# A change to a kernel

A Trainium2 kernel in raw Bass. Each change is traced through the code before it is run; then its result is given, and at the end why.

## The inputs

From the reference program:

~~~python
D_MODEL = 1024
BATCH = 1
SEQ = 512
DEPTH = 2
EPS = 1e-6
RWKV_HEADS = 8
RWKV_HEAD_DIM = 64
RWKV_DIM = RWKV_HEADS * RWKV_HEAD_DIM
DECAY_LORA = 64
AAA_LORA = 64
GATE_LORA = 160
RWKV_IN = 3 * RWKV_DIM + DECAY_LORA + AAA_LORA + GATE_LORA
GN_EPS = 64e-5
MLA_HEADS = 4
MLA_NOPE = 64
MLA_ROPE = 32
MLA_QK = MLA_NOPE + MLA_ROPE
MLA_V = 64
MLA_DIM = MLA_HEADS * MLA_V
Q_LORA = 192
KV_LORA = 128
MLA_IN = Q_LORA + KV_LORA + MLA_ROPE
ROPE_THETA = 10000.0
Q_BLOCK = 128
GMLP_GROUPS = 4
GMLP_GROUP_DIM = 64
GMLP_DIM = GMLP_GROUPS * GMLP_GROUP_DIM
CHUNK = 128
GMLP_IN = 2 * GMLP_DIM
N_IN = RWKV_IN + MLA_IN + GMLP_IN
D_MIX = RWKV_DIM + MLA_DIM + GMLP_DIM
MEM_TOKENS = 256
MEM_HEADS = 4
MEM_HEAD_DIM = 64
MEM_DIM = MEM_HEADS * MEM_HEAD_DIM
N_GROUPS = 4
EXPERTS_PER_GROUP = 8
N_EXPERTS = N_GROUPS * EXPERTS_PER_GROUP
TOP_K = 2
D_EXPERT = 512
MOE_BLOCK = 128
kernel_name = 'hybrid_rwkv7_mla_gmlp_memxattn_hmoe'
~~~

The reference program's inputs, by name, type and shape:

~~~text
x: float32 [1, 512, 1024]
mem: float32 [1, 256, 1024]
positions: int32 [1, 512]
norm_mix_g: float32 [2, 1024]
w_in: float32 [2, 1024, 2688]
shift_mu: float32 [2, 1824]
rwkv_w0: float32 [2, 512]
rwkv_w_up: float32 [2, 64, 512]
rwkv_a0: float32 [2, 512]
rwkv_a_up: float32 [2, 64, 512]
rwkv_g_up: float32 [2, 160, 512]
rwkv_k_k: float32 [2, 512]
rwkv_k_a: float32 [2, 512]
rwkv_r_k: float32 [2, 8, 64]
rwkv_ln_g: float32 [2, 512]
rwkv_ln_b: float32 [2, 512]
mla_q_norm_g: float32 [2, 192]
mla_w_uq: float32 [2, 192, 384]
mla_kv_norm_g: float32 [2, 128]
mla_w_ukv: float32 [2, 128, 512]
mla_q_g: float32 [2, 96]
mla_k_g: float32 [2, 96]
gmlp_v_norm_g: float32 [2, 256]
gmlp_ws: float32 [2, 4, 128, 128]
gmlp_b: float32 [2, 4, 128]
w_out: float32 [2, 1024, 1024]
mem_norm_g: float32 [1024]
mem_w_kv: float32 [1024, 512]
mem_k_g: float32 [64]
norm_mem_g: float32 [2, 1024]
mem_w_q: float32 [2, 1024, 256]
mem_q_g: float32 [2, 64]
mem_w_o: float32 [2, 256, 1024]
norm_ffn_g: float32 [2, 1024]
moe_w_group: float32 [2, 1024, 4]
moe_b_group: float32 [2, 4]
moe_w_expert: float32 [2, 1024, 32]
moe_b_expert: float32 [2, 32]
moe_w1: float32 [2, 32, 1024, 512]
moe_w3: float32 [2, 32, 1024, 512]
moe_w2: float32 [2, 32, 512, 1024]
~~~

## The kernel

This version passes the check below. Parts that the changes do not touch are left out, as marked.

~~~python
import numpy as np
import concourse.bass as bass
from concourse import mybir
from contextlib import ExitStack
F32 = mybir.dt.float32
I32 = mybir.dt.int32
ALU = mybir.AluOpType
ACT = mybir.ActivationFunctionType
AX = mybir.AxisListType.X
P = 128
DEPTH, SEQ, D = 2, 512, 1024
NT = SEQ // P
KD = D // P
MEM = 256
RC = 4
RH, RN = 8, 64
HEADS = 4
QK, NOPE, HALF = 96, 64, 16
NG, NE, EPG = 4, 32, 8
DE = 512
HM = DE // P
CAP = 64
# ... lines 23 to 44 left out
        self.sem, self.n = sem, 0
# ... lines 46 to 51 left out
def build(nc, xT_d, memT_d, pos_d, inv_d, colp_d, memcol_d, w_in_d, lora_d, gup_d, gup2_d, wuq_d, wukv_d, wsT_d,
          gb_d, w_out_d, wkv_d, wm_d, wr_d, br_d, we_d, out_d):
    ctx = ExitStack()
    with ctx:
        ys_d = nc.dram_tensor("expert_rows", (NE * CAP, D), F32, kind="Internal").ap()
        def sb(name, shape, dt=F32):
            return ctx.enter_context(nc.sbuf_tensor(name, shape, dt))
        stage = []
        held = [ExitStack()]
        def sem(name):
            stage.append(held[0].enter_context(nc.semaphore(name)))
            return stage[-1]
# ... lines 64 to 76 left out
        s_yg1 = [ctx.enter_context(nc.semaphore(f"first_rows_gathered{i}")) for i in range(NT)]
        s_yg2 = [ctx.enter_context(nc.semaphore(f"second_rows_gathered{i}")) for i in range(NT)]
# ... lines 79 to 84 left out
        B = [ctx.enter_context(nc.psum_tensor(f"bank{i}", [P, 512], F32)) for i in range(8)]
        xT = sb("xT", [P, KD, SEQ])
        hT = sb("hT", [P, KD, SEQ])
        ring = sb("ring", [P, 6, 4096])
        arena = sb("arena", [P, 10880])
        ident = sb("ident", [P, P])
        ones_mean = sb("ones_mean", [P, P])
        ones = sb("ones", [P, P])
        head_sum = sb("head_sum", [P, P])
        head_mean = sb("head_mean", [P, P])
        before = sb("before", [P, P])
# ... lines 96 to 104 left out
        epsc = sb("epsc", [P, 3])
# ... lines 106 to 114 left out
        memKT = sb("memKT", [P, 2, MEM])
# ... lines 116 to 136 left out
        def col(name, i=0):
            return colp[:, COLS[name] + i:COLS[name] + i + 1]
        def keep_busy(bank, n, w):
            for _ in range(n):
                nc.tensor.matmul(bank[:, 0:w], ident[:, :], mask4[:, 0:w // P, :], start=True, stop=True)
        s_par = layer_sem("params_loaded")
        s_sq, s_sqd = layer_sem("squares"), layer_sem("squares_summed")
        s_rt, s_h = layer_sem("norm_root"), layer_sem("h_ready")
        s_rr, s_rb = layer_sem("norm_factors"), layer_sem("norm_factors_spread")
# ... lines 146 to 152 left out
        rs4 = small[:, 624:628]
        def norm_squares(eng, n0, sqb, grown=None):
            for k in range(KD):
# ... lines 156 to 159 left out
                eng.activation(sqb[:, k % 2, :], xT[:, k, :], ACT.Square).then_inc(s_sq, 1)
            eng.activation(small[:, 628:629], epsc[:, 0:1], ACT.Sqrt)
# ... lines 162 to 168 left out
        def norm_mean(eng, n0, acc):
            eng.wait_ge(s_sqd, n0 * KD)
            for i in range(NT):
                last = nc.tensor.matmul(B[7][:, i:i + 1], acc[:, i * P:(i + 1) * P], ones_mean[:, 0:1],
                                        start=True, stop=True)
            last.then_inc(s_nm, 1)
        def norm_root(eng, n0):
# ... lines 176 to 190 stand in the diff
        def head_sums(bank, j, src, weight):
            return nc.tensor.matmul(bank[:, 2 * j:2 * j + 2], src, weight.rearrange("p (e n) -> p e n", e=2)
                                    [:, :, 0], start=True, stop=True)
        head_give = ring[:, 5, 1536:2048].rearrange("p (c n) -> p c n", c=RC)
        def heads_summed(bank, src):
            for c in range(RC):
                for i in range(NT):
                    last = nc.tensor.matmul(bank[32 * i:32 * i + 32, 0:P], head_pick[:, c, :],
                                            src[:, c, i * P:(i + 1) * P], start=c == 0, stop=c == RC - 1)
            return last
        def heads_given(bank, c, src):
            return nc.tensor.matmul(bank[:, :], head_give[:, c, :], src, start=True, stop=True)
        def root_by_tile(eng, out, src):
            for i in range(NT):
                rows = slice(32 * i, 32 * i + 32)
                last = eng.activation(out[rows, i * P:(i + 1) * P], src[rows, :], ACT.Sqrt)
            return last
        def head_spread(out, src):
            for e in range(2):
                last = nc.tensor.matmul(out[RN * e:RN * (e + 1), :], src[:, e:e + 1].to_broadcast([P, RN]),
# ... lines 211 to 216 stand in the diff
        def load_w_in(eng, lay, units):
            for c in units:
                c0, w = UNIT_AT[c], UNIT_W[c]
                eng.dma_start(ins_flat[c], w_in_d[lay, :, KD * c0:KD * (c0 + w)].rearrange("a p n -> p (a n)")
                              ).then_inc(s_win[c], 16)
        def load_columns(eng, lay):
            eng.dma_start(colp[:, :], colp_d[lay].rearrange("a p n -> p (a n)")).then_inc(s_col, 16)
        def token_squares(eng, i, done, means):
            if i >= 2:
                eng.wait_ge(means, i - 1)
            eng.activation(sqx[i % 2], xT[:, :, i * P:(i + 1) * P], ACT.Square).then_inc(done, 1)
# ... lines 228 to 239 stand in the diff
                    eng.indirect_dma_start(out=yg[k][i], out_offset=None, in_=ys_d,
                                           in_offset=bass.IndirectOffsetOnAxis(ap=slots_i[k][:, i:i + 1],
                                                                               axis=0)).then_inc((s_yg1, s_yg2)[k][i], 16)
        def combine_scale(eng, i, done):
            eng.wait_ge(s_yg1[i], 16 * done)
            eng.activation(yg[0][i], yg[0][i], ACT.Copy, scale=gate1[:, i:i + 1]).then_inc(s_cs, 1)
        def combine_pair(eng, i, done):
            eng.wait_ge(s_cs, i + 1)
            eng.wait_ge(s_yg2[i], 16 * done)
# ... lines 249 to 258 left out
        def combine_add(eng, i):
            eng.wait_ge(s_cf, i + 1)
            for half in range(2):
                x = xT[:, 4 * half:4 * half + 4, i * P:(i + 1) * P]
                eng.tensor_tensor(x, x, B[2 * i + half][:, :].rearrange("p (k t) -> p k t", k=4),
                                  ALU.add).then_inc(s_ca, 1)
        def combine_adds(eng, done):
            for i in range(NT):
# ... lines 267 to 272 stand in the diff
        s_vc = sem("dve_order")
        s_ac = sem("act_order")
        s_gp = sem("pool_order")
        s_done = sem("setup_done")
        s_msq = sem("mem_squares")
        s_mms = sem("mem_mean")
        s_mrt = sem("mem_root")
        s_mh = sem("mem_normed")
        s_mkv = sem("mem_kv")
        s_mev = sem("mem_kv_copied")
        s_mk2 = sem("mem_k_mean")
        vch, ach, gch = Chain(s_vc), Chain(s_ac), Chain(s_gp)
        s_im, s_ix, s_ik = sem("memory_loaded"), sem("x_loaded"), sem("w_kv_loaded")
        s_xsq, s_xms = sem("x_squares"), sem("x_means")
        memx = arena[:, 0:2048].rearrange("p (k t) -> p k t", k=KD)
        memh = arena[:, 2048:4096].rearrange("p (k t) -> p k t", k=KD)
        wkv = arena[:, 4096:8192].rearrange("p (k n) -> p k n", k=KD)
        msq = ring_view(5, 2048, 512).rearrange("p (c t) -> p c t", c=2)
        ksq = ring_view(5, 2560, 512).rearrange("p (c t) -> p c t", c=2)
        krs = ring_view(5, 3072, 512).rearrange("p (c t) -> p c t", c=2)
        memcol = small[:, 600:609]
        with nc.Block() as block:
            @block.sync
            def _(eng):
# ... lines 297 to 299 left out
                eng.dma_start(memcol, memcol_d).then_inc(s_in, 16)
                eng.dma_start(xT[:, :, :], xT_d).then_inc(s_ix, 16)
                load_columns(eng, slice(0, 1))
                eng.dma_start(wkv, wkv_d).then_inc(s_ik, 16)
# ... lines 304 to 361 left out
            def _(eng):
# ... lines 363 to 384 left out
                eng.wait_ge(s_mrt, 1)
                rs = small[:, 256:512]
                v(eng.reciprocal(rs, rs))
                for k in range(KD):
# ... lines 389 to 400 stand in the diff
                eng.wait_ge(s_im, 16)
                eng.wait_ge(s_gc, 1)
                for k in range(KD):
                    if k >= 2:
                        eng.wait_ge(s_mms, k - 1)
                    eng.activation(msq[:, k % 2, :], memx[:, k, :], ACT.Square).then_inc(s_msq, 1)
                eng.wait_ge(s_mms, KD)
                eng.activation(small[:, 256:512], B[0][:, 0:MEM], ACT.Sqrt, bias=epsc[:, 0:1]).then_inc(s_mrt, 1)
# ... lines 409 to 427 stand in the diff
                for k in range(KD):
                    eng.wait_ge(s_msq, k + 1)
# ... lines 430 to 442 stand in the diff
                    for k in range(KD):
                        last = nc.tensor.matmul(B[2 + i][:, 0:MEM], memh[:, k, i * P:(i + 1) * P],
                                                wkv[:, k, MEM:2 * MEM], start=k == 0, stop=k == KD - 1)
                    last.then_inc(s_mkv, 1)
# ... lines 447 to 453 stand in the diff
        vch, ach, gch = Chain(s_vc), Chain(s_ac), Chain(s_gp)
        for layer in range(DEPTH):
            lay = slice(layer, layer + 1)
            for chain in (vch, ach, gch):
                chain.n = 0
            if layer:
# ... lines 460 to 465 stand in the diff
            shd = nrm_acc
            dest = {12: lora, 13: gd, 14: t14, 15: cq2, 16: ckv, 17: uT[:, 0, :], 18: uT[:, 1, :]}
# ... lines 468 to 496 left out
            with nc.Block() as block:
                @block.sync
# ... lines 499 to 506 stand in the diff
                    eng.dma_start(wuq[:, :, :], wuq_d[lay].rearrange("a p k n -> p (a k) n")).then_inc(s_par, 16)
                    eng.dma_start(wukv[:, :], wukv_d[lay].rearrange("a p n -> p (a n)")).then_inc(s_par, 16)
                    eng.dma_start(wr[:, :, :], wr_d[lay].rearrange("a p k n -> p (a k) n")).then_inc(s_par, 16)
                    eng.dma_start(brb[:, :], br_d[lay].broadcast_to([P, NG + NE])).then_inc(s_par, 16)
                    eng.wait_ge(s_par, 16 * NPAR)
                @block.gpsimd
                def _(eng):
                    g = gch.on(eng)
                    if layer:
# ... lines 516 to 526 left out
                def _(eng):
                    a = ach.on(eng)
                    def evict(n):
# ... lines 530 to 535 left out
                                eng.wait_ge(s_sh, m - 1)
                            eng.activation(shp[:, m % 2, 1:SEQ + 1], B[n % 4][:, :], ACT.Copy).then_inc(s_pad, 1)
                        else:
# ... lines 539 to 551 stand in the diff
                    eng.activation(half0[:, 0:8], colp[:, COLS["w0"]:COLS["w0"] + 8], ACT.Copy, scale=0.5)
                    eng.wait_ge(s_sh, 1)
                    a(eng.activation(lora[0:64, :], lora[0:64, :], ACT.Tanh))
# ... lines 555 to 557 left out
                    for c in range(RC):
                        eng.wait_ge(s_ap, c + 1)
                        eng.activation(X4[:, c, :], B[4 + c][:, :], ACT.Tanh, scale=0.5,
                                       bias=half0[:, 4 + c:5 + c]).then_inc(s_ta, 1)
                    evict(6)
                    for c in range(RC):
                        eng.wait_ge(s_wp, c + 1)
                        eng.activation(X3[:, c, :], B[4 + c][:, :], ACT.Tanh, scale=0.5,
                                       bias=half0[:, c:c + 1]).then_inc(s_th, 1)
# ... lines 567 to 569 left out
                    eng.activation(flat(kk_sq), flat(X1), ACT.Square).then_inc(s_b2, 1)
# ... lines 571 to 594 left out
                def _(eng):
                    v = vch.on(eng)
                    order = [(n, j) for n, j in enumerate(TILE_ORDER) if TILE[j][3]]
                    def shift(m):
# ... lines 599 to 602 left out
                        eng.scalar_tensor_tensor(out=dest[j], in0=shd[:, :], scalar=col("mu", j),
                                                 in1=shp[:, m % 2, 1:SEQ + 1], op0=ALU.mult,
                                                 op1=ALU.add).then_inc(s_sh, 1)
                        eng.wait_ge(s_sh, m + 1)
                    if layer:
# ... lines 608 to 614 stand in the diff
                    for m in range(7):
                        shift(m)
                    eng.wait_ge(s_th, 4)
# ... lines 618 to 623 left out
                    for c in range(RC):
                        eng.tensor_scalar(X1[:, c, :], kT[:, c, :], col("k_k", c), None, ALU.mult).then_inc(s_b1, 1)
# ... lines 626 to 638 left out
                    eng.reciprocal(hf, hf).then_inc(s_b3, 1)
# ... lines 640 to 656 left out
                    for c in range(RC):
                        last = eng.tensor_scalar(X6[:, c, :], X4[:, c, :], col("k_a", c), half0[:, 8 + c:9 + c],
# ... lines 659 to 661 left out
                    for c in range(RC):
                        eng.scalar_tensor_tensor(out=X4[:, c, :], in0=rT[:, c, :], scalar=col("r_k", c),
# ... lines 664 to 673 left out
                        eng.wait_ge(s_bs, 2 + c)
                        v(eng.tensor_tensor(bonus[:, c, :], B[4 + c][:, :], vT[:, c, :], ALU.mult))
# ... lines 676 to 681 stand in the diff
                            nc.tensor.matmul(B[4 + c][:, :], lora_w[64:128, c * P:(c + 1) * P], lora[64:128, :],
                                             start=True, stop=True).then_inc(s_ap, 1)
# ... lines 684 to 704 left out
                    if layer:
                        keep_busy(B[7], 10, 4 * P)
                        combine_flip(eng, 0)
# ... lines 708 to 716 stand in the diff
                        eng.wait_ge(s_win[unit], 16 * layer + 16)
                        if n >= 4:
                            eng.wait_ge(s_pad, n - 3)
                        for k in range(KD):
                            if n == 0:
                                eng.wait_ge(s_h, k + 1)
                            last = nc.tensor.matmul(B[n % 4][0:w, :], ins_units[unit][:, k, u0:u0 + w], hT[:, k, :],
# ... lines 724 to 727 left out
                    eng.wait_ge(s_win[5], 16 * layer + 16)
                    for i in range(NT):
                        n = NTILE + i
                        eng.wait_ge(s_pad, n - 3)
                        for k in range(KD):
                            last = nc.tensor.matmul(B[n % 4][:, 0:288], hT[:, k, i * P:(i + 1) * P],
# ... lines 734 to 737 left out
            big = [ring[:, n, :].rearrange("p (h m t) -> p h m t", h=RH, m=4) for n in range(2)]
            XU = [ring_view(2, 1024 * n, 1024).rearrange("p (h t) -> p h t", h=RH) for n in range(2)]
# ... lines 740 to 742 left out
            Vt, Bt, Kt = [[h_flat[:, 512 * (3 * n + q):512 * (3 * n + q) + 512] for n in range(2)] for q in range(3)]
# ... lines 744 to 746 left out
            Um = ring_view(4, 512, 512).rearrange("p (h t) -> p h t", h=RH)
# ... lines 748 to 763 left out
            s_wbc = sem("tril_ak_v_copied")
# ... lines 765 to 771 left out
            s_w, s_wc, s_u, s_uc = sem("w_done"), sem("w_copied"), sem("u_done"), sem("u_copied")
            s_y, s_yc, s_st, s_stc = sem("y_done"), sem("y_copied"), sem("state_done"), sem("state_kept")
# ... lines 774 to 796 left out
            with nc.Block() as block:
                @block.tensor
                def _(eng):
                    def outputs(n):
                        s, tok = n % 2, slice(n * P, (n + 1) * P)
                        for c in range(RC):
# ... lines 803 to 806 left out
                            for m, Z in ((3, fours(Vt[s])), (2, fours(flat(Um)))):
                                for e in range(2):
                                    rows = slice(64 * e, 64 * e + 64)
# ... lines 810 to 813 left out
                    for n0 in (0, 2):
                        turned, levels = 16 * (n0 // 2), 22 * (n0 // 2)
                        if n0:
                            eng.wait_ge(s_wbc, 2)
                            eng.wait_ge(s_stc, 2)
                            eng.wait_ge(s_lr, 1)
                        for s in range(2):
                            n = n0 + s
                            tok = slice(n * P, (n + 1) * P)
                            for c in range(RC):
# ... lines 824 to 826 left out
                                for e in range(2):
                                    rows = slice(64 * e, 64 * e + 64)
                                    last = nc.tensor.matmul(B[6 * s + e][:, c * P:(c + 1) * P], AT[rows, c, tok],
                                                            BT[rows, c, tok], start=True, stop=True)
# ... lines 831 to 834 left out
                                for m, (lt, rt) in enumerate(((kT, AT), (BT, rT), (kT, rT))):
                                    for e in range(2):
                                        rows = slice(64 * e, 64 * e + 64)
                                        last = nc.tensor.matmul(B[2 + (g + e) % 4][:, m * P:(m + 1) * P],
                                                                lt[rows, c, tok], rt[rows, c, tok], start=True,
# ... lines 840 to 842 left out
                        for s in range(2):
                            n = n0 + s
                            tok = slice(n * P, (n + 1) * P)
                            for q, src in enumerate((vT, BT, kT)):
                                i = 3 * n + q
                                if i >= 2:
                                    eng.wait_ge(s_tc, i - 1)
                                for c in range(RC):
# ... lines 851 to 856 stand in the diff
                            for q in range(4):
                                if L:
# ... lines 859 to 876 left out
                        for s in range(2):
                            for h in range(RH):
# ... lines 879 to 901 left out
                        for s in range(2):
                            n = n0 + s
                            tok = slice(n * P, (n + 1) * P)
# ... lines 905 to 913 left out
                            if n < NT - 1:
                                for h in range(RH):
                                    rows = slice(64 * (h % 2), 64 * (h % 2) + 64)
                                    hs = slice(h * 64, (h + 1) * 64)
                                    last = nc.tensor.matmul(B[5][rows, (h // 2) * 64:(h // 2) * 64 + 64],
# ... lines 919 to 922 left out
                            else:
                                eng.wait_ge(s_wbc, 1)
                            for h in range(RH):
# ... lines 926 to 934 stand in the diff
                                                     stop=False)
                                    nc.tensor.matmul(B[0][:, 2 * i:2 * i + 1], sq15[0:96, t], lat_w[0:96, 1:2],
# ... lines 937 to 951 stand in the diff
                    eng.memset(lat_w[:, 2:3], 1.0 / P)
                    gch.on(eng)(eng.memset(lat_w[:, 0:2], 1.0 / 192))
# ... lines 954 to 957 left out
                    for n0 in (0, 2):
                        if n0:
                            eng.wait_ge(s_xa, 22)
                        for R in HALVES:
                            g(eng.tensor_copy(XLc[R, :, :].rearrange("p h (a two) -> p h a two", two=2)[:, :, :, 1],
                                              eye[R, :].rearrange("p (a two) -> p a two", two=2)[:, :, 1]
                                              .unsqueeze(1).to_broadcast([64, 2 * RH, 32])))
# ... lines 965 to 972 left out
                def _(eng):
                    for n0 in (0, 2):
# ... lines 975 to 985 left out
                        if n0 == 0:
                            eng.activation(sq14, t14, ACT.Square).then_inc(s_l1, 1)
                            eng.activation(sq15[0:96, :], cq2[0:96, :], ACT.Square).then_inc(s_l1, 1)
                            eng.activation(sqkv, ckv, ACT.Square).then_inc(s_l1, 1)
# ... lines 990 to 992 left out
                            eng.activation(gsq, gv.rearrange("p i (g n) -> p (i g) n", n=RN),
                                           ACT.Square).then_inc(s_gq, 1)
                        else:
                            eng.wait_ge(s_lr, 1)
                            eng.activation(lat, lat, ACT.Sqrt, bias=epsc[:, 0:1]).then_inc(s_l3, 1)
                            eng.wait_ge(s_gs, 1)
                            eng.activation(g_rs, g_rs, ACT.Sqrt, scale=1.0 / RN, bias=epsc[:, 0:1]).then_inc(s_l3, 1)
# ... lines 1000 to 1005 left out
                        for s in range(2):
                            eng.wait_ge(s_wb, n0 + s + 1)
                            eng.activation(flat(Wm[s]), B[s][:, :], ACT.Copy).then_inc(s_wbc, 1)
# ... lines 1009 to 1013 left out
                        for s in range(2):
                            n = n0 + s
                            eng.wait_ge(s_u, n + 1)
                            eng.activation(flat(Um), B[2][:, :], ACT.Copy).then_inc(s_uc, 1)
# ... lines 1018 to 1025 left out
                def _(eng):
                    v = vch.on(eng)
                    k = 0
                    for n0 in (0, 2):
# ... lines 1030 to 1074 left out
                        for s in range(2):
                            k += 1
                            eng.wait_ge(s_t1, k)
                            eng.tensor_copy(T1j[0:64, RH * s:RH * s + RH, :],
                                            B[2 + s][0:64, :].rearrange("p (h t) -> p h t", h=RH)).then_inc(s_tm, 1)
                        for s in range(2):
                            eng.wait_ge(s_u1, k - 1 + s)
                            eng.tensor_copy(XU[s][0:64, :, 64:128],
                                            B[6 + s][0:64, :].rearrange("p (h t) -> p h t", h=RH)).then_inc(s_xa, 1)
                        for s in range(2):
                            n = n0 + s
                            if n:
                                eng.wait_ge(s_w, n)
                                eng.wait_ge(s_wbc, n + 1)
# ... lines 1089 to 1098 left out
                            eng.wait_ge(s_st, n + 1)
                            v(eng.tensor_tensor(Stmp, bu, Stmp, ALU.add))
                            for e in range(2):
                                rows = slice(64 * e, 64 * e + 64)
# ... lines 1103 to 1134 left out
            with nc.Block() as block:
# ... lines 1136 to 1144 left out
                def _(eng):
                    eng.dma_start(wsm, wsT_d[lay].rearrange("a p g n -> p (a g) n")).then_inc(s_gw, 16)
                    for half in range(2):
                        for c in range(2):
                            eng.dma_start(gbb[64 * half:64 * half + 64, c, :],
                                          gb_d[lay, 2 * c + half, :].broadcast_to([64, P])).then_inc(s_gb, 16)
                @block.tensor
                def _(eng):
# ... lines 1153 to 1158 stand in the diff
                        nc.tensor.matmul(B[c][:, :], gup_w[:, c * P:(c + 1) * P], gd, start=True, stop=False)
# ... lines 1160 to 1165 stand in the diff
                    for c in range(1, RC):
                        gate(c)
                @block.scalar
                def _(eng):
                    for c in range(RC):
                        eng.wait_ge(s_gn2, c + 1)
                        eng.activation(X1[:, c, :], rT[:, c, :], ACT.Square).then_inc(s_gn3, 1)
                    eng.activation(small[:, 628:629], epsc[:, 0:1], ACT.Sqrt)
# ... lines 1174 to 1177 left out
                def _(eng):
# ... lines 1179 to 1182 left out
                    for c in range(RC):
                        if c == 0:
                            eng.wait_ge(s_gn4, 1)
                            v(eng.tensor_scalar(gn_var, B[4][:, 0:P], 1.0 / RN, GN_EPS, ALU.mult, ALU.add))
                            eng.reciprocal(gn_var, gn_var).then_inc(s_gn6, 1)
# ... lines 1188 to 1227 left out
            def mla_out(eng, h):
                rows = slice(64 * (h % 2), 64 * (h % 2) + 64)
                eng.wait_ge(s_pv, h + 1)
                eng.activation(hT[rows, 4 + h // 2, :], B[4 + h % 2][rows, :], ACT.Copy).then_inc(s_oc, 1)
# ... lines 1232 to 1245 left out
            def pv(eng, h):
                rows = slice(64 * (h % 2), 64 * (h % 2) + 64)
# ... lines 1248 to 1254 left out
            with nc.Block() as block:
                @block.sync
                def _(eng):
# ... lines 1258 to 1260 left out
                    eng.dma_start(ring[:, 5, :], wm_d[lay].rearrange("a p n -> p (a n)")).then_inc(s_wm, 16)
                @block.scalar
                def _(eng):
# ... lines 1264 to 1270 left out
                    eng.activation(qk_sq, q_sb.rearrange("p i h n -> p (i h) n"), ACT.Square).then_inc(s_r1, 1)
                    for i in range(NT):
# ... lines 1273 to 1278 left out
                        if i == 1:
                            eng.wait_ge(s_r2, 1)
                            eng.activation(qk_rs[:, 0:16], qk_rs[:, 0:16], ACT.Sqrt, scale=1.0 / QK,
                                           bias=epsc[:, 0:1]).then_inc(s_r3, 1)
                    eng.wait_ge(s_upc, 8)
                    eng.activation(k_sq, k_sb.rearrange("p i h n -> p (i h) n")[:, :, 0:NOPE],
                                   ACT.Square).then_inc(s_r1, 1)
                    eng.wait_ge(s_r2, 2)
                    eng.activation(qk_rs[:, 16:32], qk_rs[:, 16:32], ACT.Sqrt, scale=1.0 / QK,
                                   bias=epsc[:, 0:1]).then_inc(s_r3, 1)
                    for z in range(8):
                        eng.wait_ge(s_qt, z + 1)
                        dst = (qT if z < 4 else kTm)[0:QK, z % 4, :]
                        eng.activation(dst, B[z % 6][0:QK, :], ACT.Copy,
                                       scale=col("q_g" if z < 4 else "k_g")[0:QK, :]).then_inc(s_qc, 1)
                    n = 0
                    for h in range(HEADS):
                        for i in range(NT):
# ... lines 1297 to 1300 left out
                            eng.activation(Pm[n % 2][:, 0:w], B[n % 2][:, 0:w], ACT.Exp, scale=SC,
                                           bias=mx[:, n:n + 1], accum_out=sm[:, n:n + 1]).then_inc(s_ex2, 1)
# ... lines 1303 to 1449 left out
            def pv_x(eng, h):
                rows = slice(64 * (h % 2), 64 * (h % 2) + 64)
# ... lines 1452 to 1464 left out
            def out_x(eng, h):
                rows = slice(64 * (h % 2), 64 * (h % 2) + 64)
# ... lines 1467 to 1474 left out
            with nc.Block() as block:
# ... lines 1476 to 1480 left out
                def _(eng):
# ... lines 1482 to 1517 left out
                    for h in range(HEADS):
                        rows = slice(64 * (h % 2), 64 * (h % 2) + 64)
# ... lines 1520 to 1548 left out
                def _(eng):
# ... lines 1550 to 1556 left out
                    eng.activation(xf, B[2][:, 0:16], ACT.Sqrt, bias=epsc[:, 0:1]).then_inc(s_q3, 1)
# ... lines 1558 to 1576 left out
                def _(eng):
                    v = vch.on(eng)
                    def add_out(first):
                        for c in range(KD):
                            eng.wait_ge(s_o, first + c + 1)
                            eng.tensor_tensor(xT[:, c, :], xT[:, c, :], B[c % 4][:, :], ALU.add).then_inc(s_or, 1)
# ... lines 1583 to 1587 left out
                    for c in range(2):
                        if c == 0:
                            eng.wait_ge(s_q3, 1)
                            eng.reciprocal(xf, xf).then_inc(s_q5, 1)
# ... lines 1592 to 1643 left out
            s_xg, s_mu, s_hr, s_th = sem("tokens_ready"), sem("up_done"), sem("up_copied"), sem("up_flipped")
# ... lines 1645 to 1650 left out
            with nc.Block() as block:
# ... lines 1652 to 1656 left out
                def _(eng):
                    norm_spread(eng, 2)
                    keep_busy(B[6], 3, P)
                    for k in range(KD):
                        eng.wait_ge(s_h, 2 * KD + k + 1)
# ... lines 1662 to 1789 left out
            GROUPS = NE // GE
# ... lines 1791 to 1793 left out
            with nc.Block() as block:
                @block.sync
                def _(eng):
                    eng.sem_inc(s_yo[0], 32)
                    eng.sem_inc(s_yo[1], 32)
                    def turn(g, u, ups, downs, first=False, last=False):
                        z, x = u % 2, 1 - u % 2
                        if ups:
# ... lines 1802 to 1804 left out
                            eng.wait_ge(s_mu, GE * g + (u + 2))
                            load_unit(eng, x, 1, GE * g + (u + 3), s_e[3 * x + 1])
                        if downs:
                            eng.wait_ge(s_dn, GE * g + (u + 1))
                            load_unit(eng, z, 2, GE * g + (u + 2), s_e[3 * z + 2])
# ... lines 1810 to 1817 stand in the diff
                    load_unit(eng, 0, 0, 2, s_e[0])
                    eng.wait_ge(s_ua, 2)
                    load_unit(eng, 1, 0, 3, s_e[3])
                    eng.wait_ge(s_mu, 1)
# ... lines 1822 to 1829 left out
                    for z in range(2):
                        eng.wait_ge(s_yo[z], 32 * (NE // 2 + 1))
# ... lines 1832 to 1887 left out
                def _(eng):
                    def up_out(g, u):
                        w = u % 2
                        eng.wait_ge(s_mu, GE * g + (u + 1))
# ... lines 1892 to 1971 left out
            with nc.If(n_more > 0):
                with nc.Fori(0, n_more) as j:
                    e = nc.values_load(smalli[0:1, bass.ds(16 + j, 1)], min_val=0, max_val=NE - 1)
                    b = nc.values_load(smalli[0:1, bass.ds(32 + j, 1)], min_val=1, max_val=SEQ // CAP - 1)
                    with nc.Block() as block:
# ... lines 1977 to 1982 left out
                        def _(eng):
# ... lines 1984 to 1998 left out
                            for k in range(KD):
                                rows = slice(CAP * (k // 4), CAP * (k // 4) + CAP)
# ... lines 2001 to 2043 left out
        with nc.Block() as block:
# ... lines 2045 to 2060 left out
            def _(eng):
                for i in range(NT):
                    eng.wait_ge(s_ca, 2 * i + 2)
                    eng.dma_start(out_d[:, :, i * P:(i + 1) * P], xT[:, :, i * P:(i + 1) * P]).then_inc(s_out, 16)
                eng.wait_ge(s_out, 16 * NT)
_F = np.float32
def pack(inputs):
# ... lines 2068 to 2085 left out
    memcol = np.concatenate([i["mem_norm_g"].reshape(8, P).T,
# ... lines 2087 to 2093 left out
    def rows(a):
# ... lines 2095 to 2130 left out
~~~

## The check

Each version is built for the chip and then run in the instruction-level simulator with its race detector on. The run must end, and the outputs must be finite and agree with the reference within bounds. A version can fail by a data race, a semaphore race, a deadlock, NaN or inf, wrong values, a read of memory that it has not written, or a refusal by the build. The simulator fills memory that was never written with NaN and refuses most reads of bytes that still belong to an earlier tile.

## Change 1, to the kernel above

~~~diff
--- before.py
+++ after.py
@@ -176,15 +176,15 @@
             eng.wait_ge(s_nm, n0)
             eng.activation(rs4, B[7][:, 0:NT], ACT.Sqrt, bias=epsc[:, 0:1]).then_inc(s_rt, 1)
         def norm_spread(eng, n0, bank=4):
-            eng.wait_ge(s_rr, n0 + 1)
+            eng.wait_ge(s_rr, NT + n0)
             for i in range(NT):
                 last = nc.tensor.transpose(B[bank][:, i * P:(i + 1) * P],
                                            rs4[:, i:i + 1].to_broadcast([P, P]), ident[:, :])
             last.then_inc(s_rb, 1)
         def norm_scale(eng, n0, gain, bank=4):
-            eng.wait_ge(s_rt, n0 + 1)
+            eng.wait_ge(s_rt, NT + n0)
             eng.reciprocal(rs4, rs4).then_inc(s_rr, 1)
-            eng.wait_ge(s_rb, n0 + 1)
+            eng.wait_ge(s_rb, n0)
             for k in range(KD):
                 eng.scalar_tensor_tensor(out=hT[:, k, :], in0=xT[:, k, :], scalar=col(gain, k), in1=B[bank][:, :],
                                          op0=ALU.mult, op1=ALU.mult).then_inc(s_h, 1)
@@ -211,6 +211,7 @@
                                         ident[:, :], start=True, stop=True)
             return last
         sqx = [arena[:, 8192 + 1024 * z:9216 + 1024 * z].rearrange("p (k t) -> p k t", k=KD) for z in range(2)]
+        rsx = arena[:, 10240:10752]
         gate1, gate2 = small[:, 20:24], small[:, 24:28]
         slots_i = [smalli[:, 4 * k:4 * k + 4] for k in range(2)]
         yg = [[arena[:, 2048 * i + 1024 * k:2048 * i + 1024 * k + 1024] for i in range(NT)] for k in range(2)]
@@ -228,12 +229,21 @@
         def token_means(eng, i, bank, done, means):
             eng.wait_ge(done, i + 1)
             for k in range(KD):
-                last = nc.tensor.matmul(bank[:, i:i + 1], sqx[i % 2][:, k, :], ones_mean[:, 0:1], start=k == 0,
+                last = nc.tensor.matmul(bank[:, 0:P], ones_mean[:, :], sqx[i % 2][:, k, :], start=k == 0,
                                         stop=k == KD - 1)
             last.then_inc(means, 1)
-        def token_root(eng, bank, means):
-            eng.wait_ge(means, NT)
-            eng.activation(rs4, bank[:, 0:NT], ACT.Sqrt, bias=epsc[:, 0:1]).then_inc(s_rt, 1)
+        def token_root(eng, i, bank, means):
+            eng.wait_ge(means, i + 1)
+            eng.activation(rsx[:, i * P:(i + 1) * P], bank[:, 0:P], ACT.Sqrt,
+                           bias=epsc[:, 0:1]).then_inc(s_rt, 1)
+        def token_factors(eng, i):
+            eng.wait_ge(s_rt, i + 1)
+            eng.reciprocal(rsx[:, i * P:(i + 1) * P], rsx[:, i * P:(i + 1) * P]).then_inc(s_rr, 1)
+        def token_scale(eng, gain):
+            eng.wait_ge(s_rr, NT)
+            for k in range(KD):
+                eng.scalar_tensor_tensor(out=hT[:, k, :], in0=xT[:, k, :], scalar=col(gain, k), in1=rsx,
+                                         op0=ALU.mult, op1=ALU.mult).then_inc(s_h, 1)
         def combine_gather(eng):
             for i in range(NT):
                 for k in range(2):
@@ -267,6 +277,8 @@
                 combine_pair(eng, i, done)
                 if i:
                     combine_add(eng, i - 1)
+                if done < DEPTH and i >= 2:
+                    token_factors(eng, i - 2)
             combine_add(eng, NT - 1)
         s_in = sem("inputs_loaded")
         s_gc = sem("pool_const")
@@ -389,12 +401,9 @@
                     eng.scalar_tensor_tensor(out=memh[:, k, :], in0=memx[:, k, :], scalar=memcol[:, k:k + 1],
                                              in1=rs, op0=ALU.mult, op1=ALU.mult).then_inc(s_mh, 1)
                 eng.wait_ge(s_col, 16)
-                norm_scale(eng, 0, "g_mix", 6)
-                eng.wait_ge(s_mrt, 2)
-                v(eng.reciprocal(krs, krs))
-                for c in range(2):
-                    eng.scalar_tensor_tensor(out=memKT[:, c, :], in0=B[c][:, 0:MEM], scalar=memcol[:, 8:9],
-                                             in1=krs[:, c, :], op0=ALU.mult, op1=ALU.mult).then_inc(s_mev, 1)
+                for i in range(NT):
+                    token_factors(eng, i)
+                token_scale(eng, "g_mix")
             @block.scalar
             def _(eng):
                 a = ach.on(eng)
@@ -409,19 +418,18 @@
                 eng.wait_ge(s_ix, 16)
                 for i in range(NT):
                     token_squares(eng, i, s_xsq, s_xms)
-                token_root(eng, B[7], s_xms)
+                    if i:
+                        token_root(eng, i - 1, B[(1, 2, 3, 7)[i - 1]], s_xms)
+                token_root(eng, NT - 1, B[7], s_xms)
                 eng.wait_ge(s_done, 1)
                 a(eng.activation(sinT[:, :, :], small[:, 32:96].rearrange("p (i j) -> p i j", i=NT), ACT.Sin))
                 a(eng.activation(cosT[:, :, :], small[:, 160:224].rearrange("p (i j) -> p i j", i=NT), ACT.Sin))
                 for c in range(2):
                     eng.wait_ge(s_mkv, c + 1)
-                    eng.activation(ksq[:, c, :], B[c][:, 0:MEM], ACT.Square).then_inc(s_msq, 1)
+                    eng.activation(ksq[:, c, :], B[4 + c][:, 0:MEM], ACT.Square).then_inc(s_msq, 1)
                 for i in range(2):
                     eng.wait_ge(s_mkv, 3 + i)
                     eng.activation(memV[:, i, :], B[2 + i][:, 0:MEM], ACT.Copy).then_inc(s_mev, 1)
-                eng.wait_ge(s_mk2, 2)
-                eng.activation(krs[:, 0, :], B[4][:, 0:MEM], ACT.Sqrt, bias=epsc[:, 0:1])
-                eng.activation(krs[:, 1, :], B[5][:, 0:MEM], ACT.Sqrt, bias=epsc[:, 0:1]).then_inc(s_mrt, 1)
             @block.tensor
             def _(eng):
                 eng.wait_ge(s_gc, 1)
@@ -430,13 +438,15 @@
                     nc.tensor.matmul(B[0][:, 0:MEM], ones_mean[:, :], msq[:, k % 2, :], start=k == 0,
                                      stop=k == KD - 1).then_inc(s_mms, 1)
                 for i in range(NT):
-                    token_means(eng, i, B[7], s_xsq, s_xms)
-                norm_spread(eng, 0, 6)
+                    token_means(eng, i, B[(1, 2, 3, 7)[i]], s_xsq, s_xms)
+                for _ in range(6):
+                    nc.tensor.matmul(B[5][:, 0:P], ones_mean[:, :], ones[:, :], start=True, stop=True)
                 eng.wait_ge(s_ik, 16)
                 eng.wait_ge(s_mh, KD)
+                eng.wait_ge(s_rt, NT)
                 for c in range(2):
                     for k in range(KD):
-                        last = nc.tensor.matmul(B[c][:, 0:MEM], wkv[:, k, c * P:(c + 1) * P], memh[:, k, :],
+                        last = nc.tensor.matmul(B[4 + c][:, 0:MEM], wkv[:, k, c * P:(c + 1) * P], memh[:, k, :],
                                                 start=k == 0, stop=k == KD - 1)
                     last.then_inc(s_mkv, 1)
                 for i in range(2):
@@ -447,7 +457,7 @@
                 eng.wait_ge(s_msq, KD + 2)
                 eng.wait_ge(s_gc, 2)
                 for c in range(2):
-                    nc.tensor.matmul(B[4 + c][:, 0:MEM], head_mean[:, :], ksq[:, c, :], start=True,
+                    nc.tensor.matmul(B[6 + c][:, 0:MEM], head_mean[:, :], ksq[:, c, :], start=True,
                                      stop=True).then_inc(s_mk2, 1)
         end_stage()
         s_vc, s_ac, s_gp = layer_sem("dve_order_l"), layer_sem("act_order_l"), layer_sem("pool_order_l")
@@ -460,6 +470,8 @@
                 s_cs, s_cb, s_cf, s_ca = (sem("rows_scaled"), sem("combined"), sem("combine_flipped"),
                                           sem("combine_added"))
                 s_xsq, s_xms = sem("x_squares"), sem("x_means")
+            if not layer:
+                s_kr, s_kd = sem("memory_key_roots"), sem("memory_keys_done")
             s_pj, s_pad, s_sh = sem("proj_done"), sem("proj_copied"), sem("proj_shifted")
             nrm_sq = arena[:, 8704:9728].rearrange("p (a t) -> p a t", a=2)
             nrm_acc = arena[:, 9728:10240]
@@ -499,8 +511,8 @@
                 def _(eng):
                     if layer:
                         load_columns(eng, lay)
-                        eng.wait_ge(s_yg2[NT - 1], 16 * layer)
-                        load_w_in(eng, lay, (0, 2, 4, 5))
+                        eng.wait_ge(s_yg1[NT - 1], 16 * layer)
+                        load_w_in(eng, lay, (1, 0, 2, 4, 5))
                     eng.dma_start(lora_w[:, :], lora_d[lay].rearrange("a p n -> p (a n)")).then_inc(s_par, 16)
                     eng.dma_start(gup_w[:, :], gup_d[lay].rearrange("a p n -> p (a n)")).then_inc(s_par, 16)
                     eng.dma_start(gup2_w[:, :], gup2_d[lay].rearrange("a p n -> p (a n)")).then_inc(s_par, 16)
@@ -539,13 +551,18 @@
                             eng.activation(dest[j][0:w, :], B[n % 4][0:w, :], ACT.Copy).then_inc(s_pad, 1)
                     if layer:
                         eng.activation(small[:, 628:629], epsc[:, 0:1], ACT.Sqrt)
-                        combine_scale(eng, 0, layer)
                         for i in range(NT):
-                            if i < NT - 1:
-                                combine_scale(eng, i + 1, layer)
+                            combine_scale(eng, i, layer)
+                        for i in range(NT):
                             eng.wait_ge(s_ca, 2 * i + 2)
                             token_squares(eng, i, s_xsq, s_xms)
-                        token_root(eng, B[0], s_xms)
+                            if i:
+                                token_root(eng, i - 1, B[2 * i - 2], s_xms)
+                        token_root(eng, NT - 1, B[2 * NT - 2], s_xms)
+                    if not layer:
+                        for c in range(2):
+                            eng.activation(krs[:, c, :], B[6 + c][:, 0:MEM], ACT.Sqrt,
+                                           bias=epsc[:, 0:1]).then_inc(s_kr, 1)
                     evict(0)
                     evict(1)
                     eng.wait_ge(s_col, 16 * layer + 16)
@@ -608,7 +625,15 @@
                         combine_adds(eng, layer)
                     eng.wait_ge(s_col, 16 * layer + 16)
                     if layer:
-                        norm_scale(eng, 0, "g_mix")
+                        for i in (NT - 2, NT - 1):
+                            token_factors(eng, i)
+                        token_scale(eng, "g_mix")
+                    else:
+                        for c in range(2):
+                            eng.wait_ge(s_kr, c + 1)
+                            v(eng.reciprocal(krs[:, c, :], krs[:, c, :]))
+                            eng.scalar_tensor_tensor(out=memKT[:, c, :], in0=B[4 + c][:, 0:MEM], scalar=memcol[:, 8:9],
+                                                     in1=krs[:, c, :], op0=ALU.mult, op1=ALU.mult).then_inc(s_kd, 1)
                     v(eng.tensor_scalar(half0[:, 8:12], colp[:, COLS["k_a"]:COLS["k_a"] + 4], -1.0, 1.0,
                                         ALU.mult, ALU.add))
                     eng.wait_ge(s_gp, 1)
@@ -676,6 +701,8 @@
                 @block.tensor
                 def _(eng):
                     def lora_a():
+                        if not layer:
+                            eng.wait_ge(s_kd, 2)
                         eng.wait_ge(s_par, 16 * NPAR)
                         eng.wait_ge(s_sh, 1)
                         for c in range(RC):
@@ -708,9 +735,8 @@
                         for i in range(NT):
                             if i < NT - 1:
                                 combine_flip(eng, i + 1)
-                            token_means(eng, i, B[0], s_xsq, s_xms)
-                        norm_spread(eng, 0)
-                        keep_busy(B[1], 3, P)
+                            token_means(eng, i, B[2 * i], s_xsq, s_xms)
+                        keep_busy(B[1], 6, P)
                     between = {5: lora_a, 6: lora_decay, 10: kk_sums, 11: kk_spread, NTILE + 1: bonus_sums}
                     for n, j in enumerate(TILE_ORDER):
                         u0, w, unit, _s = TILE[j]
@@ -851,6 +877,9 @@
                                     last = nc.tensor.transpose(B[i % 2][:, c * P:(c + 1) * P], src[:, c, tok],
                                                                ident[:, :])
                                 last.then_inc(s_tr, 1)
+                                if i > 3 * n0:
+                                    keep_busy(B[6], 1, 2 * P)
+                        keep_busy(B[6], 2, 2 * P)
                         eng.wait_ge(s_tc, 3 * n0 + 6)
                         eng.wait_ge(s_gm, RH * n0 + 2 * RH)
                         for L in range(5):
@@ -926,9 +955,18 @@
                                 last = nc.tensor.matmul(B[2][:, h * 64:(h + 1) * 64], XU[s][:, h, :], Wm[s][:, h, :],
                                                         start=True, stop=True)
                             last.then_inc(s_u, 1)
+                            eng.wait_ge(s_uc, n + 1)
+                            if n < NT - 1:
+                                for h in range(RH):
+                                    rows = slice(64 * (h % 2), 64 * (h % 2) + 64)
+                                    last = nc.tensor.matmul(B[3][rows, (h // 2) * 64:(h // 2) * 64 + 64],
+                                                            Bt[s][:, h * 64:(h + 1) * 64], Um[:, h, :], start=True,
+                                                            stop=True)
+                                last.then_inc(s_st, 1)
                             if n == 0:
                                 eng.wait_ge(s_lw, 1)
                                 eng.wait_ge(s_l1, 3)
+                                eng.wait_ge(s_wbc, 2)
                                 for i in range(NT):
                                     t = slice(i * P, (i + 1) * P)
                                     nc.tensor.matmul(B[0][:, 2 * i:2 * i + 1], sq14[:, t], lat_w[:, 0:1], start=True,
@@ -937,15 +975,9 @@
                                                      start=False, stop=True)
                                     last = nc.tensor.matmul(B[0][:, 2 * i + 1:2 * i + 2], sqkv[:, t], lat_w[:, 2:3],
                                                             start=True, stop=True)
+                                    if i % 2:
+                                        keep_busy(B[1], 1, 4 * P)
                                 last.then_inc(s_l2, 1)
-                            eng.wait_ge(s_uc, n + 1)
-                            if n < NT - 1:
-                                for h in range(RH):
-                                    rows = slice(64 * (h % 2), 64 * (h % 2) + 64)
-                                    last = nc.tensor.matmul(B[3][rows, (h // 2) * 64:(h // 2) * 64 + 64],
-                                                            Bt[s][:, h * 64:(h + 1) * 64], Um[:, h, :], start=True,
-                                                            stop=True)
-                                last.then_inc(s_st, 1)
                         outputs(n0 + 1)
                 @block.gpsimd
                 def _(eng):
@@ -1153,6 +1185,7 @@
                     for c in range(RC):
                         nc.tensor.matmul(B[c][:, :], head_mean[:, :], rT[:, c, :], start=True,
                                          stop=True).then_inc(s_gn1, 1)
+                    keep_busy(B[5], 3, 2 * P)
                     eng.wait_ge(s_gn3, RC)
                     heads_summed(B[4], X1).then_inc(s_gn4, 1)
                     def gate(c):
@@ -1160,6 +1193,7 @@
                         nc.tensor.matmul(B[c][:, :], gup2_w[:, c * P:(c + 1) * P], sg2, start=False,
                                          stop=True).then_inc(s_gg, 1)
                     gate(0)
+                    keep_busy(B[6], 3, 2 * P)
                     eng.wait_ge(s_gn5, 1)
                     for c in range(RC):
                         heads_given(B[4 + c], c, gn_rs).then_inc(s_gn7, 1)
@@ -1810,8 +1844,6 @@
                         if last and u == GE - 2 and layer < DEPTH - 1:
                             eng.wait_ge(s_ua, NE)
                             load_w_in(eng, slice(layer + 1, layer + 2), (3,))
-                            eng.wait_ge(s_mu, NE - 1)
-                            load_w_in(eng, slice(layer + 1, layer + 2), (1,))
                         eng.wait_ge(s_ys, GE * g + (u + 3))
                         store_rows(eng, z, GE * g + u)
                     eng.wait_ge(s_ua, 1)
~~~

### Trace

**Step 1. The hunks in order.**
- norm_spread/norm_scale: waits on `s_rr` and `s_rt` become `NT + n0`; `s_rb` becomes `n0`.
- New `rsx = arena[:, 10240:10752]`.
- token_means writes `bank[:, 0:P]`; token_root works per tile; token_factors and token_scale are new.
- combine_adds calls `token_factors(i - 2)`.
- Setup DVE: norm_scale and the memKT work leave; token_factors and token_scale come in.
- Setup ACT: roots over banks 1, 2, 3, 7; ksq reads `B[4 + c]`; krs leaves.
- Setup PE: those banks, six dummies into B[5], a wait on `s_rt`, keys in B[4 + c], key means in B[6 + c].
- Layer 0: `s_kr`, `s_kd`, krs and memKT, with a guard in lora_a.
- Layer 1: sync waits `s_yg1`, loads unit 1; ACT scales first; per-tile means in B[2i].
- Scan stage: fillers in B[6] and B[1]; the B[3] state matmul moves; wait `s_wbc` 2.
- Group-norm stage: fillers in B[5], B[6].
- Expert stage: unit 1 load removed.

**Step 2. Norm counts.** token_root increments `s_rt` four times and token_factors `s_rr` four times per layer. The norm with n0 = 1 then needs the fifth increment: `NT + n0` = 5. With n0 = 2 it is 6. norm_spread no longer runs for n0 = 0, so `s_rb` is 1 at n0 = 1 and 2 at n0 = 2, matching `wait_ge(s_rb, n0)`. Both layers start from the same count only if layer semaphores are cleared; the old waits of `n0 + 1`, used in setup and again in layer 1, needed the same.

**Step 3. Setup squares and roots.** ACT issues squares 0, squares 1, root 0 from B[1], squares 2 (after `s_xms` 1), root 1 from B[2], squares 3 (after 2), root 2 from B[3], root 3 from B[7]. PE's means i waits `s_xsq` i + 1. Does a root wait for a mean that waits for it? Root 0 needs means 0, which needs only squares 0, so no cycle exists. Each tile has its own bank, so ACT reads one while PE writes another.
The new mean has stationary `ones_mean` and moving [P, P], giving the mean of 1024 squares spread over all partitions, provided `ones_mean` holds 1/D as before. The slice `rsx[:, i*P:...]` is the per-token layout that token_scale multiplies.

**Step 4. rsx bytes.** sqx occupies 8192:10240, rsx 10240:10752, and the arena ends at 10880. Setup's memx, memh and wkv end at 8192; yg ends at 8192. No printed tenant overlaps. Other tenants of the tail in the first layer block are in left-out lines.
token_scale waits `s_rr` NT, the completion of its own reciprocals. The Trainium skill's Vector engine page says a same-engine read after write needs a semaphore; this wait is one.

**Step 5. Setup PSUM reuse.** Dummies write B[5] from `ones_mean` and `ones`. Who writes `ones`, and is that before `s_gc` 1? The Pool block is left out, so this stays unseen. B[5] has no earlier reader; the c = 1 key matmul follows on the same PE queue.
The value matmuls reuse B[2] and B[3], and head_mean reuses B[7], all read by token_root. `eng.wait_ge(s_rt, NT)` comes before all three. ACT's roots precede its Sin and `s_mkv` waits, so no cycle.
ACT squares B[4 + c] after `s_mkv` c + 1. `s_msq` ends at KD + 2, as PE waits. `s_mrt` now reaches 1, and the only printed remaining wait is 1.

**Step 6. Keys carried into layer 0.** B[4] and B[5] hold keys, B[6] and B[7] means, krs is in ring 5 at 3072:3584. The setup block ends first. ACT takes roots from B[6 + c]; DVE waits `s_kr` c + 1, reciprocates under the chain, reads B[4 + c] and increments `s_kd`. Different banks are read, so no collision between ACT and DVE.
PE projections use `B[n % 4]`, banks 0 to 3. lora_a, called at n = 5, writes B[4 + c] after `wait_ge(s_kd, 2)`, which also implies both reads of B[6] and B[7]. keep_busy on B[7] is only under `if layer`. Does DVE need PE for `s_kd`? Only ACT's roots, which precede `evict(0)`. No cycle.
Whether a left-out line reuses ring 5 or counts `s_vc` absolutely in this block cannot be read.

**Step 7. Layer 1 combine by trips.** DVE i = 0: pair 0. i = 1: pair 1, add 0. i = 2: pair 2, add 1, then token_factors(0) waits `s_rt` 1. ACT gives root 0 after squares 1, which needs `s_ca` 4; add 1 supplied it. Root 0 also needs means 0, which PE issues after flip 1; pair 1 is done.
i = 3: pair 3, add 2, token_factors(1) waits `s_rt` 2. Root 1 follows squares 2 (`s_ca` 6, from add 2; `s_xms` 1). Means 1 follows flip 2. Then add 3, and factors 2 and 3 after `s_col`. Squares 3 waits `s_ca` 8, given before those factors. No deadlock.
Last combine: `done < DEPTH` is false, so no factors there.

**Step 8. Layer 1 banks.** Means i overwrites B[2i], which add i read; it waits `s_xsq` i + 1, after ACT's `s_ca` 2i + 2. Flip i + 1 uses B[2i + 2] and B[2i + 3], fresh. The six fillers in B[1] follow means 3, long after add 0. Projection 0 in B[0] waits `s_h`, which follows all four roots. Hence B[2], B[4] and B[6] are free as well.

**Step 9. Weight loads.** Unit 1 now arrives in layer 1, raising `s_win[1]` to 32 = `16 * layer + 16`. The gathers write the arena and these loads the ring, so waiting `s_yg1` rather than `s_yg2` drops no printed hazard. Units 0 to 5 are still all loaded, unit 3 by the expert stage.

**Step 10. B[6] fillers in the scan.** `B[6 * s + e]` makes B[6] hold an AT·BT product for s = 1. The first filler comes at i = 3·n0 + 1, before `wait_ge(s_gm, RH * n0 + 2 * RH)`. Has that product been copied out? The copies and PE's waits at 831 to 834 and 840 to 842 are left out. If one engine evacuates it before the later products whose banks recycle, a recycling wait would cover it, but this is not printed. For n0 = 2, earlier B[6] users include the `XU` copies, which chunk 0's outputs require. The question stays open.

**Step 11. B[1] fillers and the moved state matmul.** ACT copies B[0] and B[1] to Wm, giving `s_wbc` 1 and 2, before any Um copy. PE waits `s_wbc` 2 before writing B[0] latents and B[1] fillers. ACT's `s_l1` squares are printed ahead of those copies. The state matmul keeps its `s_uc` wait; B[3] is written sooner, but its T1 reader feeds the levels already passed. Fillers open groups in another bank than the latents, so `first_mm` clears nothing there (PSUM page of the Trainium skill).

**Step 12. Group-norm fillers.** B[5] and B[6] have no printed reader before heads_given, which follows on PE. Shapes are [P, 256] from two `mask4` blocks, within a bank.

**Step 13. Weighing.** No printed line yields a fault. Open risks are B[6] in step 10 (a race if unread), `ones` in step 5 and krs aliasing. The riskiest printed access, lora_a over B[4 + c], is closed by `eng.wait_ge(s_kd, 2)`. The forecast is a pass, with a data race as the main alternative.

Verdict before the run: it passes the check (chance of passing: 73 in 100).

### Result

The version passed the check. It also gave the right result on a Trainium2 chip.

## Why change 1 passed

A near version failed with a data race:

~~~text
PsumBankConflict: PSUM bank conflict (core 0): Activation READ(bank1) and the earlier PE WRITE(bank1) both use PSUM bank 1, partitions 0-31, and nothing orders them: the earlier instruction is PE instruction #24 and engine Activation is only synchronized with PE instructions through #16.
Prior Instruction I-331 :  PE Matmult out=[dt.float32@bank1_set+128:[[512, 128], [1, 128]]] in=[dt.float32@arena_set+10112:[[10880, 128], [1, 128]], dt.float32@ones_mean_set:[[128, 128], [1, 128]]] start_tensor_calc=False stop_tensor_calc=True tile_size=(128, 128) tile_position=(0, 0)  update:S[x_means]++1
[cut]
~~~

From that version to this one:

~~~diff
--- before.py
+++ after.py
@@ -230,10 +230,10 @@
             eng.wait_ge(done, i + 1)
             for k in range(KD):
-                last = nc.tensor.matmul(bank[:, i * P:(i + 1) * P], ones_mean[:, :], sqx[i % 2][:, k, :], start=k == 0,
+                last = nc.tensor.matmul(bank[:, 0:P], ones_mean[:, :], sqx[i % 2][:, k, :], start=k == 0,
                                         stop=k == KD - 1)
             last.then_inc(means, 1)
         def token_root(eng, i, bank, means):
             eng.wait_ge(means, i + 1)
-            eng.activation(rsx[:, i * P:(i + 1) * P], bank[:, i * P:(i + 1) * P], ACT.Sqrt,
+            eng.activation(rsx[:, i * P:(i + 1) * P], bank[:, 0:P], ACT.Sqrt,
                            bias=epsc[:, 0:1]).then_inc(s_rt, 1)
         def token_factors(eng, i):
@@ -420,6 +420,6 @@
                     token_squares(eng, i, s_xsq, s_xms)
                     if i:
-                        token_root(eng, i - 1, B[1], s_xms)
-                token_root(eng, NT - 1, B[1], s_xms)
+                        token_root(eng, i - 1, B[(1, 2, 3, 7)[i - 1]], s_xms)
+                token_root(eng, NT - 1, B[7], s_xms)
                 eng.wait_ge(s_done, 1)
                 a(eng.activation(sinT[:, :, :], small[:, 32:96].rearrange("p (i j) -> p i j", i=NT), ACT.Sin))
@@ -439,8 +439,10 @@
                                      stop=k == KD - 1).then_inc(s_mms, 1)
                 for i in range(NT):
-                    token_means(eng, i, B[1], s_xsq, s_xms)
-                keep_busy(B[5], 6, P)
+                    token_means(eng, i, B[(1, 2, 3, 7)[i]], s_xsq, s_xms)
+                for _ in range(6):
+                    nc.tensor.matmul(B[5][:, 0:P], ones_mean[:, :], ones[:, :], start=True, stop=True)
                 eng.wait_ge(s_ik, 16)
                 eng.wait_ge(s_mh, KD)
+                eng.wait_ge(s_rt, NT)
                 for c in range(2):
                     for k in range(KD):
@@ -556,6 +558,6 @@
                             token_squares(eng, i, s_xsq, s_xms)
                             if i:
-                                token_root(eng, i - 1, B[0], s_xms)
-                        token_root(eng, NT - 1, B[0], s_xms)
+                                token_root(eng, i - 1, B[2 * i - 2], s_xms)
+                        token_root(eng, NT - 1, B[2 * NT - 2], s_xms)
                     if not layer:
                         for c in range(2):
@@ -734,5 +736,5 @@
                             if i < NT - 1:
                                 combine_flip(eng, i + 1)
-                            token_means(eng, i, B[0], s_xsq, s_xms)
+                            token_means(eng, i, B[2 * i], s_xsq, s_xms)
                         keep_busy(B[1], 6, P)
                     between = {5: lora_a, 6: lora_decay, 10: kk_sums, 11: kk_spread, NTILE + 1: bonus_sums}
~~~

The weakest place is the per-tile pipeline: ACT takes root i - 1 while PE may already be writing the means of tile i. `token_root` waits only `means >= i + 1`, so nothing orders root 0 against tile 1's matmuls. What keeps this safe is the bank choice: `B[(1, 2, 3, 7)[i]]` in setup, `B[2 * i]` in layer 1. `eng.wait_ge(s_rt, NT)` then holds PE until all four roots are done, before B[2], B[3] and B[7] are reused.

In setup the near version put every tile in B[1] at `bank[:, i * P:(i + 1) * P]`. Its message fits exactly. The output at bank1+128 is tile 1, and arena+10112 is 9216 + 7 * 128, the last k of `sqx[1]`. Eight memory means plus eight for tile 0 make 16, the point through which ACT is synchronized; tile 1's eight end at #24. The printed part of the message names the read without its instruction, but it can only be root 0: the roots are the only ACT reads of B[1] in setup, and root 1 already waits for two means, which reaches #24.

The rule comes from the message and from the Trainium skill's PSUM page: two engines collide on one bank and quadrant even at disjoint columns. Layer 1's B[0] in the near version has the same pattern; the printed message does not report it.

The trace in hindsight. The forecast was right. Step 3 decided it: "Each tile has its own bank, so ACT reads one while PE writes another" is the real protection; step 5 added the `s_rt` wait and step 8 the layer 1 banks. Step 13 named lora_a over B[4 + c] as the riskiest access; it is properly closed by `s_kd`, but the near failure lay in the mean banks. Steps 4, 5, 6 and 10 left doubts on left-out lines: arena tail tenants, who writes `ones`, ring 5 reuse, and the B[6] evacuation. The simulator pass settles them for the checker. The chip run shows a right result but does not prove every ordering.

To carry over. When a single PSUM read after a loop is split into one read per trip, check whether PE's next trip writes the same bank and quadrant while the other engine reads; disjoint columns do not protect, so a separate bank or quadrant or a wait must.
